# A change to a kernel

A Trainium2 kernel in raw Bass. Each change is traced through the code before it is run; then its result is given, and at the end why.

## The inputs

From the reference program:

~~~python
D_MODEL = 1024
BATCH = 1
SEQ = 256
DEPTH = 1
GRID_W = 64
CTX_LEN = 256
RMS_EPS = 1e-6
N_MOD = 6
NA_HEADS = 8
NA_HEAD_DIM = 64
NA_WIDTH = NA_HEADS * NA_HEAD_DIM
WIN_ROWS = 8
WIN_COLS = 16
NA_QCB = 16
NA_KCB = 32
HG_HEADS = 4
HG_DK = 128
HG_DV = 128
HG_KEY_WIDTH = HG_HEADS * HG_DK
HG_WIDTH = HG_HEADS * HG_DV
HG_CHUNK = 64
GQA_Q_HEADS = 8
GQA_KV_HEADS = 2
GQA_HEAD_DIM = 64
GQA_Q_WIDTH = GQA_Q_HEADS * GQA_HEAD_DIM
GQA_KV_WIDTH = GQA_KV_HEADS * GQA_HEAD_DIM
GQA_BLOCK = 128
ROPE_THETA = 10000.0
N_BRANCHES = 3
BRANCH_W = 512
N_GROUPS = 4
EXPERTS_PER_GROUP = 4
N_EXPERTS = N_GROUPS * EXPERTS_PER_GROUP
TOP_K = 2
EXPERT_HIDDEN = 512
IN_SPLITS = (NA_WIDTH, NA_WIDTH, NA_WIDTH,
             HG_KEY_WIDTH, HG_KEY_WIDTH, HG_KEY_WIDTH, HG_WIDTH, HG_WIDTH,
             GQA_Q_WIDTH, GQA_KV_WIDTH, GQA_KV_WIDTH,
             D_MODEL, D_MODEL, D_MODEL)
kernel_name = 'hybrid_na_hgrn2_gqa_hmoe_dit'
_drawn_inputs = setup_inputs
def setup_inputs(seed: int = 0) -> dict:
    key = jax.random.key(seed)
    ks = iter(jax.random.split(key, 32))
    d = D_MODEL
    def nrm(shape, s):
        return jax.random.normal(next(ks), shape, jnp.float32) * s
    return {
        'x': nrm((BATCH, SEQ, d), 1.0),
        'c': nrm((BATCH, d), 1.0),
        'ctx': nrm((BATCH, CTX_LEN, d), 1.0),
        'c_ctx': nrm((d,), 1.0),
        'w_ada': nrm((DEPTH, d, N_MOD * d), 0.5 * d ** -0.5),
        'b_ada': nrm((DEPTH, N_MOD * d), 0.02),
        'g_mix': 1.0 + nrm((DEPTH, d), 0.1),
        'g_ffn': 1.0 + nrm((DEPTH, d), 0.1),
        'w_in': nrm((DEPTH, d, IN_COLS), d ** -0.5),
        'na_rpb': nrm((DEPTH, NA_HEADS, 2 * WIN_ROWS - 1, 2 * WIN_COLS - 1), 0.1),
        'hg_lb_logits': nrm((DEPTH, 2, HG_KEY_WIDTH), 1.0),
        'hg_norm_g': 1.0 + nrm((DEPTH, HG_DV), 0.1),
        'gqa_qnorm_g': 1.0 + nrm((DEPTH, GQA_HEAD_DIM), 0.1),
        'gqa_knorm_g': 1.0 + nrm((DEPTH, GQA_HEAD_DIM), 0.1),
        'w_branch': nrm((DEPTH, N_BRANCHES, BRANCH_W, d), BRANCH_W ** -0.5),
        'w_out': nrm((DEPTH, d, d), d ** -0.5),
        'w_group_router': nrm((DEPTH, d, N_GROUPS), d ** -0.5),
        'b_group_router': nrm((DEPTH, N_GROUPS), 0.01),
        'w_expert_router': nrm((DEPTH, d, N_EXPERTS), d ** -0.5),
        'b_expert_router': nrm((DEPTH, N_EXPERTS), 0.01),
        'w_exp_gate': nrm((DEPTH, N_EXPERTS, d, EXPERT_HIDDEN), d ** -0.5),
        'w_exp_up': nrm((DEPTH, N_EXPERTS, d, EXPERT_HIDDEN), d ** -0.5),
        'w_exp_down': nrm((DEPTH, N_EXPERTS, EXPERT_HIDDEN, d), EXPERT_HIDDEN ** -0.5),
        'g_final': 1.0 + nrm((d,), 0.1),
    }
def setup_inputs(seed=0):
    import zlib
    import numpy as np
    out = dict(_drawn_inputs(seed))
    spreads = {}
    factors = {'b_ada': 3.642,
     'g_mix': 2.972,
     'na_rpb': 8.0,
     'hg_norm_g': 4.031,
     'gqa_qnorm_g': 8.0,
     'gqa_knorm_g': 8.0,
     'b_group_router': 53.874,
     'b_expert_router': 64.0,
     'g_ffn': 4.481}
    for name, (base, spread) in spreads.items():
        noise = np.random.default_rng([zlib.crc32(name.encode()), seed]).standard_normal(out[name].shape)
        drawn = base * np.exp(spread * noise) if base else spread * noise
        out[name] = jnp.asarray(drawn.astype(out[name].dtype))
    for name, factor in factors.items():
        out[name] = (out[name] * factor).astype(out[name].dtype)
    return out
~~~

## The kernel

This version passes the check below. Parts that the changes do not touch are left out, as marked.

~~~python
import numpy as np
import concourse.bass as bass
from concourse import mybir
from concourse.alu_op_type import AluOpType as ALU
from contextlib import ExitStack
F32 = mybir.dt.float32
I32 = mybir.dt.int32
I8 = mybir.dt.int8
ACT = mybir.ActivationFunctionType
AX = mybir.AxisListType
P = 128
D = 1024
KD = D // P
L = 256
NT = L // P
GRID = 64
ROWS = L // GRID
WR, WC = 8, 16
HD = 64
NH = 8
HGH = 4
NE = 16
NG = 4
EPG = NE // NG
# ... lines 25 to 27 left out
CAP = 64
PAIRS = NE // 2
# ... lines 30 to 32 left out
NEG = -1e30
RB = ROWS + 2
ROUTES = NG + NE
# ... lines 36 to 40 left out
SLOT = 4096
# ... lines 42 to 44 left out
LAST = PAIRS - 1
STORED = LAST * P
# ... lines 47 to 50 left out
MIX_K = KD // MIXES
# ... lines 52 to 68 left out
ROW_GROUPS = (4, 5, 10, 11)
# ... lines 70 to 100 left out
def build(nc, d):
    ctx = ExitStack()
    with ctx:
        TOTAL = 56451
        sb = ctx.enter_context(nc.sbuf_tensor("sb", [P, TOTAL], F32))
        banks = [ctx.enter_context(nc.psum_tensor(f"bank{i}", [P, 512], F32)) for i in range(8)]
# ... lines 107 to 109 left out
        pv_bank = banks[7]
        route_bank = (banks[7], banks[6])
        def at(start, *dims):
            n = int(np.prod(dims))
            v = sb[:, start:start + n]
            if len(dims) == 2:
                v = v.rearrange("p (a b) -> p a b", b=dims[1])
            if len(dims) == 3:
                v = v.rearrange("p (a b c) -> p a b c", b=dims[1], c=dims[2])
            return v
# ... lines 120 to 126 left out
        X = at(A0 + 9216, 8, L)
# ... lines 128 to 145 left out
        C0 = F0 + 8192
        rstd_row = at(C0, 512)
        QR = at(C0 + 1024, 4, L)
        row5 = at(C0 + 1024, D)
        v_hg = at(C0 + 2048, 4, 512)
        x_nat = at(C0 + 2048, NT, D)
        ada_rows = at(C0 + 2048, 2, 512)
        AT = at(C0 + 4096, 4, 512)
# ... lines 154 to 163 left out
        y_sb = at(C0 + 7168, D)
# ... lines 165 to 174 left out
        S_now = [at(C0 + 12288 + 256 * i, NT, P) for i in range(2)]
        y_back = at(5 * SLOT, 2 * NT, D)
        acc, sq_out = at(6 * SLOT, NT, D), (at(6 * SLOT + 2048, 1024), at(6 * SLOT + 3072, 1024))
        normed, xg, g_last = at(7 * SLOT, NT, D), at(7 * SLOT + 2048, NT, 512), at(7 * SLOT + 3072, D)
# ... lines 179 to 181 left out
        def keep(n, *dims):
            v = at(pos[0], *dims) if dims else at(pos[0], n)
            pos[0] += n
            assert pos[0] <= TOTAL, pos[0]
            return v
        small = keep(SMALL)
        def sm(name):
            o, dims = SM[name]
            return small[:, o:o + int(np.prod(dims))] if len(dims) == 1 else at(E0 + o, *dims)
        ident, ones, slots_iota = sm("ident"), sm("ones"), sm("iota")
# ... lines 192 to 209 left out
        r_all = keep(2 * ROUTES, NT, ROUTES)
        r_gm, r_gs, r_sm = keep(2), keep(2), keep(2)
        r_m1, r_m2, r_w1, r_w2, r_d = keep(2), keep(2), keep(2), keep(2), keep(2)
        r_const = keep(ROUTES)
        x1_part, x1_bias = keep(4), keep(2)
# ... lines 215 to 230 stand in the diff
        ada_sum.update({6: at(C0 + 11264, 512), 7: at(C0 + 11776, 512), 8: at(C0 + 12288, 512),
                        9: quarter[:, 0:512]})
        places = [slot[s][:, 2048 * h:2048 * h + 2048] for s in RING_SLOTS for h in range(2)]
        places = [[p[:, 512 * b:512 * b + 512] for b in range(4)]
                  for p in places + [spare.rearrange("p t d -> p (t d)"), tables_half]]
# ... lines 236 to 242 stand in the diff
            return ctx.enter_context(nc.semaphore(name))
        x_in = [sem(f"x_in{i}") for i in range(4)]
# ... lines 245 to 247 left out
        sq_by = {"act": sem("sq_by_act"), "dve": sem("sq_by_dve")}
        c_in, small_in, bias_in, masks_in, xnat_in, glast_in = [sem(n) for n in (
# ... lines 250 to 256 stand in the diff
        out_by = {"act": sem("fill_out_act"), "dve": sem("fill_out_dve")}
        shared_ready, shared_out = sem("shared_ready"), sem("shared_out")
# ... lines 259 to 273 left out
        x1_ready, x1_sum, x1_root, xn_ready = sem("x1_ready"), sem("x1_sum"), sem("x1_root"), sem("xn_ready")
        x1_bias_ready, x1_rec = sem("x1_bias_ready"), sem("x1_rec")
        xT_ready = sem("xT_ready")
        xT_out = {"act": sem("xT_out_act"), "dve": sem("xT_out_dve")}
        shift_ready, shift_sum, const_ready = sem("shift_ready"), sem("shift_sum"), sem("const_ready")
# ... lines 279 to 287 stand in the diff
        y_stored, y_in = sem("y_stored"), [sem(f"y_in{i}") for i in range(2 * NT)]
        gather_ready, h_out = sem("gather_ready"), sem("h_out")
        gate_ready, up_ready, silu_ready = sem("gate_ready"), sem("up_ready"), sem("silu_ready")
        he_ready, turned, heT_ready = sem("he_ready"), sem("hidden_turned"), sem("heT_ready")
        down_ready, y_out = sem("down_ready"), sem("y_out")
# ... lines 293 to 295 left out
        xg_ready, stored = sem("xg_ready"), sem("stored")
        fin_by = {"act": sem("fin_ready_act"), "dve": sem("fin_ready_dve")}
        v_step, p_step, a_step = sem("vector_step"), sem("pool_step"), sem("scalar_step")
# ... lines 299 to 323 left out
        def _(sp):
# ... lines 325 to 347 left out
            for g in range(MIXES):
                sp.dma_start(ada_mix[g].rearrange("p a b -> p (a b)"), d["ada_mix"][g, :, :]).then_inc(mix_in[g], 16)
                cols = slice(1024 * g, 1024 * g + 1024)
# ... lines 351 to 354 left out
            for n, name in enumerate(FRONT):
# ... lines 356 to 365 left out
                cols = SLOT // 2 if name == "gkv" else SLOT
# ... lines 367 to 380 left out
                if name == "gate2":
                    sp.wait_ge(b_ready, 1)
                    sp.dma_start(b_rows, d["b_rows"][:, 0:2, :]).then_inc(brow_in, 16)
                    sp.dma_start(row5.rearrange("p (a b) -> p a b", a=2), d["b_rows"][:, 2:4, :]).then_inc(row5_in, 16)
                    sp.dma_start(x_nat, d["x_nat"]).then_inc(xnat_in, 16)
# ... lines 386 to 419 left out
            sp.wait_ge(up_ready, LAST)
# ... lines 421 to 423 left out
            with sp.If(n_pass > 1):
                with sp.Fori(1, n_pass) as p:
                    with sp.Fori(0, PAIRS) as j:
                        sp.wait_ge(down_ready, (p * PAIRS + j) * 2)
# ... lines 428 to 439 stand in the diff
            steps = [0]
            def link(ins):
                steps[0] += 1
                ins.then_inc(p_step, 1)
                pool.wait_ge(p_step, steps[0])
# ... lines 445 to 448 left out
                pool.tensor_tensor(c_, sm("cos"), gn, ALU.mult)
                last = pool.tensor_tensor(s_, sm("sin"), gs, ALU.mult)
# ... lines 451 to 494 left out
            for n in range(LAST):
                pool.wait_ge(token_rows_ready, 2 * n + 2)
                pool.wait_ge(y_out, 2 * n + 2)
                pool.indirect_dma_start(d["y_rows"][:, :], bass.IndirectOffsetOnAxis(token_rows[:, n:n + 1], 0), y_sb, None,
# ... lines 499 to 509 stand in the diff
        def _(act):
            act.dma_start(cvec, d["cvec"]).then_inc(c_in, 16)
# ... lines 512 to 521 left out
            act.activation(rstd_row, pv_bank[:, :], ACT.Sqrt, bias=sm("eps"), scale=1.0 / D).then_inc(rms_root, 1)
            for g in range(MIXES):
# ... lines 524 to 526 left out
                act.activation(ada_rows[:, g % 2, :], score[g % 2][:, :], ACT.Copy).then_inc(mix_out, 1)
            act.wait_ge(lb_in, 1)
            act.activation(lb_e, lb_e, ACT.Exp).then_inc(lb_ready, 1)
            def fill(n):
                name, i, who = FILLS[n]
                assert who == "act"
                ps = banks[BANK_OF[n]]
                act.wait_ge(fill_ready, n + 1)
                two = ps[:, :].rearrange("p (a b) -> p a b", a=2)
                done = out_by["act"]
                if name in ("ff", "fb"):
                    act.activation(forget[:, :, 4 * (name == "fb") + i, :], two, ACT.Sigmoid).then_inc(done, 1)
                elif name in ("hq", "hg"):
                    raw, sig = (QR, sig_q) if name == "hq" else (bT, sig_g)
                    act.activation(raw[:, 2 * i:2 * i + 2, :], two, ACT.Copy)
                    act.activation(sig[:, 2 * i:2 * i + 2, :], two, ACT.Sigmoid).then_inc(done, 1)
                elif name == "hi":
                    act.activation(v_hg[:, i, :], ps[:, :], ACT.Copy).then_inc(done, 1)
                elif name == "nk":
                    act.activation(na_k[:, i, :], ps[:, :], ACT.Copy).then_inc(done, 1)
                elif name == "nq":
                    act.activation(na_q[:, 2 * i:2 * i + 2, :], two, ACT.Copy, scale=QSCALE).then_inc(done, 1)
                elif name == "nv":
                    if i == 0:
                        act.wait_ge(silu_hg, 2)
                    act.activation(na_v[:, i, :], ps[:, :], ACT.Copy).then_inc(done, 1)
                elif name == "gq":
                    act.activation(gq[:, i, :], ps[:, :], ACT.Copy).then_inc(done, 1)
                elif name == "gkv":
                    act.activation(gkv[:, 2 * i:2 * i + 2, :], two, ACT.Copy).then_inc(done, 1)
                elif name[:4] == "gate":
                    c = 4 * int(name[4:]) + 2 * i
                    if c == 0:
                        act.wait_ge(shared_out, shared_no("s0", 1) + 1)
                    act.activation(gates[:, c:c + 2, :], two, ACT.Copy).then_inc(done, 1)
            def level_keys(v):
                m = 1 << (v - 1)
                act.wait_ge(xy_ready, v + 1)
                dst = k_level.rearrange("p h l -> p (h l)").rearrange("p (b s m) -> p b s m", s=2, m=m)
# ... lines 566 to 583 left out
            for i in range(STEPS):
# ... lines 585 to 592 left out
                if i == G_STEP:
                    act.wait_ge(g_sum, 1)
                    act.activation(g_ms, g_ms, ACT.Sqrt, bias=sm("eps"), scale=1.0 / HD).then_inc(g_root, 1)
# ... lines 596 to 600 left out
            for t in range(NT):
                for i in range(2):
                    u = 2 * t + i
                    cols = slice(512 * i, 512 * i + 512)
# ... lines 605 to 612 left out
                    if i == 0:
                        act.activation(x1_bias[:, t:t + 1], x1_part[:, u:u + 1], ACT.Identity, bias=sm("eps"),
                                       scale=1.0 / D).then_inc(x1_bias_ready, 1)
                act.wait_ge(x1_bias_ready, t + 1)
                act.activation(stat[:, t:t + 1], x1_part[:, u:u + 1], ACT.Sqrt, bias=x1_bias[:, t:t + 1],
                               scale=1.0 / D).then_inc(x1_root, 1)
            act.wait_ge(x1_rec, NT)
            act.wait_ge(xT_ready, 2 * NT)
            act.activation(x_nat[:, 1, :], x_nat[:, 1, :], ACT.Copy, scale=x1_inv[:, 1:2]).then_inc(xn_ready, 1)
            act.wait_ge(gexp_in, 1)
            act.activation(r_eg, r_eg, ACT.Exp).then_inc(gexp_out, 1)
            act.wait_ge(gexp_in, 2)
            act.activation(r_d, r_d, ACT.Exp).then_inc(gexp_out, 1)
            def pair(n):
                act.wait_ge(gate_ready, n + 1)
                act.wait_ge(he_ready, n)
                act.activation(sl, banks[2][:, :], ACT.Silu).then_inc(silu_ready, 1)
                act.wait_ge(turned, n + 1)
                act.wait_ge(down_ready, 2 * n)
# ... lines 632 to 641 stand in the diff
                u = 2 * i + t
                return act.activation(sq_out[i][:, 512 * t:512 * t + 512], acc[:, t, 512 * i:512 * i + 512], ACT.Square,
# ... lines 644 to 656 left out
            for t in range(NT):
# ... lines 658 to 661 left out
                act.activation(stat[:, 2 + t:3 + t], fin_part[:, NT + t:NT + t + 1], ACT.Sqrt, bias=fin_bias[:, t:t + 1],
                               scale=1.0 / D).then_inc(fin_root, 1)
            for t in range(NT):
                act.wait_ge(xg_ready, t + 1)
# ... lines 666 to 682 stand in the diff
                if i == 0:
                    take_slot(g)
                if name in ("fb", "nk"):
                    for k in range(KD):
                        ins = pe.matmul(ps[:, :], lhs(w, k, i * P), hT[:, k, :], start=(k == 0), stop=(k == KD - 1))
                elif name in ("hq", "hg", "nq") or name[:4] == "gate":
                    for c in range(2):
                        for k in range(KD):
                            ins = pe.matmul(ps[:, c * L:(c + 1) * L], lhs(w, k, (2 * i + c) * P), hT[:, k, 0:L],
                                            start=(k == 0), stop=(k == KD - 1))
                elif name in ("hi", "nv", "gq"):
                    for k in range(KD):
                        ins = pe.matmul(ps[:, :], hT[:, k, i * P:(i + 1) * P], w[:, k * 512:(k + 1) * 512],
                                        start=(k == 0), stop=(k == KD - 1))
                elif name == "gkv":
                    for c in range(2):
                        for k in range(KD):
                            t = 2 * i + c
                            ins = pe.matmul(ps[:, c * 256:(c + 1) * 256], hT[:, k, t * P:(t + 1) * P],
                                            w[:, k * 256:(k + 1) * 256], start=(k == 0), stop=(k == KD - 1))
                elif name[:2] == "br":
                    b = int(name[2])
                    src = (aT, bT, cT)[b]
                    for c in range(2):
                        for k in range(4):
# ... lines 708 to 718 stand in the diff
                    pe.sem_inc(w_used, 1)
            def take_shared(n):
# ... lines 721 to 767 left out
            def outputs():
                pe.wait_ge(xy_ready, LEVELS + 2)
                pe.wait_ge(shared_out, shared_no("lev8", 1) + 1)
                for i in range(2):
                    ps = take_shared(shared_no("o", i))
                    for hh in range(2):
                        h = 2 * i + hh
                        for t in range(NT):
                            o = ps[:, hh * L + t * P:hh * L + (t + 1) * P]
                            cols = slice(h * P, (h + 1) * P)
# ... lines 778 to 936 left out
            def keep_warm(n):
                for _ in range(n):
                    pe.matmul(banks[2][:, 0:256], ident, small[:, 0:256], start=True, stop=True)
# ... lines 940 to 949 left out
            def route(t, h):
                if t == 0 and h == 0:
                    pe.wait_ge(const_ready, 1)
                if t == 0:
                    pe.wait_ge(xT_out["dve"], h + 1)
                elif h == 0:
                    pe.wait_ge(xT_out["act"], 1)
                else:
                    pe.wait_ge(xT_out["dve"], 3)
                for c in range(4):
                    k = 4 * h + c
                    ins = pe.matmul(route_bank[t][:, 0:ROUTES], xT[t][h][:, c, :], sm("router")[:, k, 0:ROUTES],
                                    start=(k == 0), stop=(k == KD - 1))
# ... lines 963 to 990 stand in the diff
                    pe.wait_ge(h_out, 2 * n)
                for i in halves:
                    for c in range(4):
                        for t in range(NT):
                            ins = pe.matmul(banks[i][:, c * P:(c + 1) * P], x_nat[:, t, (4 * i + c) * P:(4 * i + c + 1) * P],
                                            S[:, t, :], start=(t == 0), stop=(t == NT - 1))
# ... lines 997 to 1006 stand in the diff
                return lambda k, e: places[(2 * (q + k // 4) + e) % LAP][k % 4]
            def whole(m, o=0):
                return lambda k, e: slot[PASS_SLOTS[m][e]][:, o + k * 512:o + (k + 1) * 512]
            def take_half(q):
# ... lines 1011 to 1018 stand in the diff
                        take_half(q + k // 4)
                    if n is not None and k % 4 == 0:
                        pe.wait_ge(h_out, 2 * n + (k // 4 + 1))
                    for e in range(2):
                        ins = pe.matmul(bank[e * CAP:(e + 1) * CAP, :], lhsT[:, k, e * CAP:(e + 1) * CAP], weights_at(k, e),
# ... lines 1024 to 1029 left out
            def gate(n, weights_at, q=None):
                pe.wait_ge(silu_ready, n)
                two_experts(banks[2], weights_at, KD, h_sb, q=q, n=n).then_inc(gate_ready, 1)
            def up(n, weights_at, q=None):
                pe.wait_ge(he_ready, n)
                two_experts(banks[3], weights_at, KD, h_sb, q=q).then_inc(up_ready, 1)
# ... lines 1036 to 1041 left out
            def down(n, i, weights_at, q=None):
                if i == 0:
                    pe.wait_ge(heT_ready, n + 1)
                    pe.wait_ge(y_out, 2 * n)
                two_experts(banks[4 + i], weights_at, KH, heT, q=q).then_inc(down_ready, 1)
            def turn_weighted(n):
                pe.wait_ge(weighted, n - (LAST - 1))
                pe.wait_ge(cutT_ready, n - LAST)
# ... lines 1050 to 1052 left out
            def scatter(n, halves=range(2)):
                pe.wait_ge(cutT_ready, n - (LAST - 1))
                for i in halves:
                    pe.wait_ge(y_out, 2 * n + (i + 1))
# ... lines 1057 to 1063 stand in the diff
                if n < LAST:
                    tokens_of_slots(n, S_now[n % 2])
                if n < LAST:
                    gather(n + 1, S_now[(n + 1) % 2], (0,))
# ... lines 1068 to 1077 left out
            with pe.If(n_pass > 1):
                with pe.Fori(1, n_pass) as p:
                    with pe.Fori(0, PAIRS) as j:
                        n = p * PAIRS + j
                        pe.wait_ge(scat_out, (n - LAST) * 4)
# ... lines 1083 to 1095 left out
        def _(dve):
            steps = [0]
            def link(ins):
                steps[0] += 1
                ins.then_inc(v_step, 1)
                dve.wait_ge(v_step, steps[0])
# ... lines 1102 to 1111 left out
            def add_ada(g):
                n = shared_no("ada", g)
                ps = shared_wait(n)
                if g in ROW_GROUPS:
# ... lines 1116 to 1118 left out
                    dst = row2[:, 512 * r:512 * r + 512]
                    dve.tensor_tensor(dst, ps[:, :], b_rows[:, r, :], ALU.add).then_inc(shared_out, 1)
                else:
                    parts, dst = ps[:, :].rearrange("p (c q) -> p c q", c=4), mod[:, 4 * g:4 * g + 4, 0]
# ... lines 1123 to 1125 left out
            for g in range(MIXES):
                ks = slice(MIX_K * g, MIX_K * g + MIX_K)
# ... lines 1128 to 1253 left out
                dve.scalar_tensor_tensor(out=bT, in0=o_sb, scalar=sm("hg_g"), in1=bT, op0=ALU.mult, op1=ALU.mult)\
# ... lines 1255 to 1285 left out
            def values_out(k):
                dve.wait_ge(pv_ready, 4 * (k + 1))
                dst = (aT if k < 2 else cT)[:, :, (k % 2) * P:(k % 2 + 1) * P]
# ... lines 1289 to 1314 left out
            link(dve.tensor_tensor(A_ffn, A_ffn, sm("g_ffn"), ALU.mult))
# ... lines 1316 to 1337 left out
            dve.tensor_tensor(r_const, r_const, sm("router_b"), ALU.add).then_inc(const_ready, 1)
            dve.wait_ge(xnat_in, 16)
            def residual(n):
                i, t = int(FILLS[n][0][3]), FILLS[n][1]
                cols = slice(512 * i, 512 * i + 512)
                dve.wait_ge(fill_ready, n + 1)
                dve.tensor_tensor(spare[:, t, cols], banks[BANK_OF[n]][:, :], row2[:, cols], ALU.mult).then_inc(dve_out, 1)
                dve.wait_ge(dve_out, emptied(n)[1])
                dve.tensor_tensor(x_nat[:, t, cols], x_nat[:, t, cols], spare[:, t, cols], ALU.add).then_inc(x1_ready, 1)
# ... lines 1347 to 1349 left out
            def rstd(t):
                dve.wait_ge(x1_root, t + 1)
                dve.reciprocal(x1_inv[:, t:t + 1], stat[:, t:t + 1]).then_inc(x1_rec, 1)
                dve.wait_ge(x1_rec, t + 1)
            def logits(t):
                dve.wait_ge(router_ready, t + 1)
                return dve.scalar_tensor_tensor(out=r_all[:, t, :], in0=route_bank[t][:, 0:ROUTES],
                                                scalar=x1_inv[:, t:t + 1], in1=r_const, op0=ALU.mult, op1=ALU.add)
            first_out = fill_no("out0")
# ... lines 1359 to 1412 stand in the diff
                link(dve.tensor_scalar(r_w1, r_d, 1.0, None, ALU.add))
                link(dve.tensor_tensor(r_w1, r_w1, r_gs, ALU.mult))
                link(dve.reciprocal(r_w1, r_w1))
                link(dve.tensor_tensor(r_w2, r_w1, r_d, ALU.mult))
            def weighted_choices():
                dve.tensor_tensor(oh1, oh1, wide(r_w1, NE), ALU.mult)
# ... lines 1419 to 1432 stand in the diff
                iota = slots_iota.unsqueeze(1).unsqueeze(1).broadcast_to([P, NT, 2, CAP])
                dve.tensor_tensor(dst.rearrange("p t (e c) -> p t e c", c=CAP), iota, experts_of(posm, j),
                                  ALU.is_equal).then_inc(cut_ready, 1)
            def weigh(src, n, j):
                dve.wait_ge(cut_ready, n + 1)
# ... lines 1438 to 1444 stand in the diff
                    dve.wait_ge(gather_ready, 2 * n + (i + 1))
                    for c in range(4):
                        k = 4 * i + c
                        ins = dve.tensor_scalar(h_sb[:, k, :], banks[i][:, c * P:(c + 1) * P], A_ffn[:, k:k + 1],
                                                mod[:, 3 * KD + k, 0:1], ALU.mult, ALU.add)
                    ins.then_inc(h_out, 1)
            def gated(n):
# ... lines 1452 to 1454 left out
                dve.tensor_tensor(he, sl, banks[3][:, :], ALU.mult).then_inc(he_ready, 1)
            def turned_out(n):
                dve.wait_ge(turn_ready, n - (LAST - 1))
                dve.tensor_copy(ST_now, banks[7][:, 0:NT * P].rearrange("p (t c) -> p t c", t=NT)).then_inc(cutT_ready, 1)
# ... lines 1459 to 1461 left out
            def scattered(n, halves=range(2)):
                for i in halves:
                    for t in range(NT):
                        dve.wait_ge(scat_ready, 4 * (n - LAST) + (2 * i + t + 1))
                        y = acc[:, t, 512 * i:512 * i + 512]
                        ins = dve.tensor_tensor(y, y, banks[(0, 1, 7, 2)[2 * i + t]][:, :], ALU.add)
# ... lines 1468 to 1476 stand in the diff
                    dve.wait_ge(y_stored, 16 * n)
# ... lines 1478 to 1495 stand in the diff
            dve.wait_ge(row5_in, 16)
            for i in range(2):
                dve.wait_ge(row5_ready, i + 1)
                part = row5[:, 512 * i:512 * i + 512]
                dve.tensor_tensor(part, part, banks[4 + i][:, :], ALU.add).then_inc(row5_out, 1)
# ... lines 1501 to 1513 left out
            for t in range(NT):
                dve.tensor_scalar(acc[:, t, :], x_nat[:, t, :], stat[:, t:t + 1], None, ALU.mult)
            dve.drain()
            dve.sem_inc(acc_ready, 1)
            gated(LAST)
# ... lines 1519 to 1526 stand in the diff
            dve.drain()
            scaled_tokens()
# ... lines 1529 to 1548 left out
            for t in range(NT):
# ... lines 1550 to 1552 left out
                dve.scalar_tensor_tensor(out=normed[:, t, 512:1024], in0=acc[:, t, 512:1024], scalar=stat[:, 2 + t:3 + t],
                                         in1=g_last[:, 512:1024], op0=ALU.mult, op1=ALU.mult).then_inc(fin_by["dve"], 1)
SM = {}
# ... lines 1556 to 1562 stand in the diff
    SMALL += int(np.prod(_dims))
SMALL_FIRST = SM["ones"][0]
def columns(v):
    return v.reshape(-1, P).T
def shape_constants():
    f = np.float32
    i = np.arange(P)
    rank = np.arange(NE, 0, -1, dtype=f)
# ... lines 1571 to 1575 left out
    cos = np.concatenate([np.cos(ang)] * 2, axis=-1).reshape(NT, P, HD).transpose(1, 0, 2)
    sin = np.concatenate([-np.sin(ang), np.sin(ang)], axis=-1).reshape(NT, P, HD).transpose(1, 0, 2)
    return {
        "ident": np.eye(P, dtype=f), "ones": np.ones((P, P), f),
        "upto": (i[:, None] <= i[None, :]).astype(f),
# ... lines 1581 to 1587 stand in the diff
    out = np.zeros((P, LEVELS - 1, P), np.int8)
    for v in range(LEVELS - 1):
# ... lines 1590 to 1594 left out
def bias_layout(rpb):
    col = np.arange(GRID)
# ... lines 1597 to 1612 left out
def kernel(**inputs):
# ... lines 1614 to 1619 left out
    part = {}
# ... lines 1621 to 1623 left out
        part[name] = w_in[:, at_:at_ + n]
# ... lines 1625 to 1684 left out
~~~

## The check

Each version is built for the chip and then run in the instruction-level simulator with its race detector on. The run must end, and the outputs must be finite and agree with the reference within bounds. A version can fail by a data race, a semaphore race, a deadlock, NaN or inf, wrong values, a read of memory that it has not written, or a refusal by the build. The simulator fills memory that was never written with NaN and refuses most reads of bytes that still belong to an earlier tile. The race detector takes semaphore waits and drains, with what follows from them, as order. Queue order serves between TensorE's matmuls and transposes, except in the row-tile case below; on another engine it does not order a compute instruction's write after an earlier compute instruction's read, whatever the distance. It also counts as data races, when nothing orders them, two engines on one PSUM bank and 32-partition quadrant, reads included; two matmuls from different row tiles of one tiling mode into one bank and quadrant; and two Pool instructions in which different Q7 cores both read or both write the same 16 partitions, the cores being counted from each operand's start partition. A wait on an engine's compute instruction covers its earlier compute instructions. Most reads of SBUF or PSUM bytes last written under another tensor's name are refused, padding included.

## Change 1, to the kernel above

~~~diff
--- before.py
+++ after.py
@@ -215,16 +215,15 @@
         r_t, r_sel, r_eg = keep(8, NT, NG), keep(8, NT, NG), keep(8, NT, NG)
         r_em, r_et = keep(32, NT, NE), keep(32, NT, NE)
         oh1, oh2 = keep(32, NT, NE), keep(32, NT, NE)
-        member, comb, posm = keep(32, NT, NE), keep(32, NT, NE), keep(32, NT, NE)
+        member, posm = keep(32, NT, NE), keep(32, NT, NE)
         count, over = keep(1), keep(3)
         passes_f = keep(1)
-        slot_of, slot_ok = keep(32, NT, NE), keep(4)
-        slot_at, slot_w = keep(4), keep(4)
+        slot_weight = keep(LAST)
         SW_now, ST_now = at(C0 + 6144, NT, P), at(C0 + 6144 + NT * P, NT, P)
         x1_inv = keep(2)
         spare = keep(NT * D, NT, D)
         xT = [[at(C0 + 6144, 4, P), at(C0 + 6656, 4, P)],
-              [at(C0 + 12288, 4, P), at(C0 + 5120, 4, P)]]
+              [at(C0 + 5632, 4, P), at(C0 + 5120, 4, P)]]
         ada_part = [spare[:, i, :] for i in range(2)]
         ada_sum = {g: at(F0 + 4096 + 512 * i, 512) for i, g in enumerate(ROW_GROUPS)}
         ada_sum.update({10: at(C0, 512), 11: at(C0 + 512, 512)})
@@ -236,7 +235,8 @@
         places.append([q[:, 512 * b:512 * b + 512] for q in (at(C0 + 4096, SLOT // 4), quarter) for b in range(2)])
         fin_part, fin_bias = keep(4), keep(2)
         token_rows = ctx.enter_context(nc.sbuf_tensor("token_rows", [P, LAST], I32))
-        token_of = keep(NT * NE, NT, NE)
+        token_weight = keep(2 * NT * NE, NT, 2 * NE)
+        token_of, comb = [token_weight.rearrange("p t (e k) -> p t e k", k=2)[:, :, :, k] for k in range(2)]
         masks = ctx.enter_context(nc.sbuf_tensor("masks", [P, LEVELS - 1, P], I8))
         passes = ctx.enter_context(nc.sbuf_tensor("passes", [1, 1], I32))
         def sem(name):
@@ -250,7 +250,7 @@
             "c_in", "small_in", "bias_in", "masks_in", "xnat_in", "glast_in")]
         w_in_ = [sem(f"weights_in{i}") for i in range(FSLOTS)]
         place_in = [sem(f"place_in{i}") for i in range(LAP)]
-        pass_in = [[sem(f"pass_in{m}{e}") for e in range(2)] for m in range(3)]
+        pass_in = [sem(f"pass_in{m}") for m in range(3)]
         w_used = sem("weights_used")
         ada_in, ada_part_used, ada_summed = [sem("ada_in0"), sem("ada_in1")], sem("ada_part_used"), sem("ada_summed")
         fill_ready = sem("fill_ready")
@@ -279,9 +279,10 @@
         router_ready, gexp_in, gexp_out = sem("router_ready"), sem("gexp_in"), sem("gexp_out")
         member_ready, pos_ready, passes_ready = sem("member_ready"), sem("pos_ready"), sem("passes_ready")
         choice_ready = sem("choice_ready")
+        first_cut, xn_first = sem("first_tile_cut"), sem("xn_first")
         token_of_ready, token_sum, token_rows_ready = sem("token_of_ready"), sem("token_sum"), sem("token_rows_ready")
         rows_cleared = sem("rows_cleared")
-        acc_ready, rows_weighted, pool_rows = sem("acc_ready"), sem("rows_weighted"), sem("pool_rows")
+        acc_ready, pool_rows = sem("acc_ready"), sem("pool_rows")
         cut_ready = sem("cut_for_gather")
         weighted, turn_ready, cutT_ready = sem("weighted_slots"), sem("slots_turned"), sem("cut_for_scatter")
         first_blocks_used, half_used = sem("first_blocks_used"), sem("half_used")
@@ -428,12 +429,11 @@
                         for m in range(3):
                             for e in range(2):
                                 sp.dma_start(slot[PASS_SLOTS[m][e]], d["expert_w"][bass.ds(j * 6 + (3 * e + m), 1), :, :]
-                                             .rearrange("a p n -> p (a n)")).then_inc(pass_in[m][e], 16)
-            for i in (1, 0):
-                for t in range(NT):
-                    cols = slice(512 * i, 512 * i + 512)
-                    sp.wait_ge(fin_by["act" if i == 0 else "dve"], t + 1)
-                    sp.dma_start(d["out"][t * P:t * P + P, cols], normed[:, t, cols]).then_inc(stored, 16)
+                                             .rearrange("a p n -> p (a n)")).then_inc(pass_in[m], 16)
+            for t, i in ((0, 1), (0, 0), (1, 1)):
+                cols = slice(512 * i, 512 * i + 512)
+                sp.wait_ge(fin_by["act" if i == 0 else "dve"], t + 1)
+                sp.dma_start(d["out"][t * P:t * P + P, cols], normed[:, t, cols]).then_inc(stored, 16)
             sp.wait_ge(stored, 16 * 2 * NT)
         @block.gpsimd
         def _(pool):
@@ -499,11 +499,11 @@
                                         bounds_check=2 * L - 1, oob_is_err=False).then_inc(y_stored, 16)
             pool.wait_ge(up_ready, LAST)
             pool.wait_ge(y_stored, 16 * LAST)
-            for q in range(2 * NT):
+            for q in (1, 0, NT, NT + 1):
                 pool.dma_start(y_back[:, q, :], d["y_rows"][q * P:q * P + P, :]).then_inc(y_in[q], 16)
             pool.wait_ge(acc_ready, 1)
             for q in (1, NT + 1):
-                pool.wait_ge(rows_weighted, q // NT + 1)
+                pool.wait_ge(y_in[q], 16)
                 pool.tensor_tensor(acc[:, 1, :], acc[:, 1, :], y_back[:, q, :], ALU.add).then_inc(pool_rows, 1)
                 pool.wait_ge(pool_rows, q // NT + 1)
         @block.scalar
@@ -632,10 +632,6 @@
                 act.activation(heT, banks[6][:, :].rearrange("p (a b) -> p a b", b=P), ACT.Copy).then_inc(heT_ready, 1)
             for n in range(PAIRS):
                 pair(n)
-            act.wait_ge(acc_ready, 1)
-            for q in (1, NT + 1):
-                act.wait_ge(y_in[q], 16)
-                act.activation(y_back[:, q, :], y_back[:, q, :], ACT.Copy, scale=slot_w[:, q:q + 1]).then_inc(rows_weighted, 1)
             act.wait_ge(passes_ready, 2)
             n_pass = act.value_load(passes[0:1, 0:1], min_val=1, max_val=MAXPASS)
             def squares(t, i):
@@ -666,17 +662,19 @@
                 act.wait_ge(fin_rec, t + 1)
                 act.activation(normed[:, t, 0:512], xg[:, t, :], ACT.Copy, scale=stat[:, 2 + t:3 + t])\
                    .then_inc(fin_by["act"], 1)
+            act.wait_ge(fin_by["act"], NT)
+            act.dma_start(d["out"][P:2 * P, 0:512], normed[:, 1, 0:512]).then_inc(stored, 16)
         @block.tensor
         def _(pe):
             def take_slot(n):
                 pe.wait_ge(w_in_[SLOT_OF[n]], 16 * len([m for m in earlier(n) + [n] if m]))
             def lhs(w, k, c, width=512):
                 return w[:, k * width + c:k * width + c + P]
-            def fill(n):
+            def fill(n, ks=range(KD)):
                 name, i, _ = FILLS[n]
                 ps = banks[BANK_OF[n]]
                 before = [m for m in range(n) if BANK_OF[m] == BANK_OF[n]]
-                if before:
+                if before and ks[0] == 0:
                     wait_emptied(pe, before[-1])
                 g = FRONT.index(name)
                 w = slot[SLOT_OF[g]]
@@ -708,11 +706,13 @@
                             ins = pe.matmul(ps[:, c * L:(c + 1) * L], lhs(w, k, (2 * i + c) * P, D), src[:, k, :],
                                             start=(k == 0), stop=(k == 3))
                 elif name[:3] == "out":
-                    for k in range(KD):
+                    for k in ks:
                         if name == "out0" and i == 0 and k % 2 == 0:
                             pe.wait_ge(out_by["dve"], 8 + k // 2 + 1)
                         ins = pe.matmul(ps[:, :], yT[:, k, i * P:(i + 1) * P], w[:, k * 512:(k + 1) * 512],
                                         start=(k == 0), stop=(k == KD - 1))
+                if ks[-1] < KD - 1:
+                    return
                 ins.then_inc(fill_ready, 1)
                 if name not in [f[0] for f in FILLS[n + 1:]]:
                     pe.wait_ge(fill_ready, n + 1)
@@ -963,28 +963,45 @@
                 if h == 1:
                     ins.then_inc(router_ready, 1)
             first_out = fill_no("out0")
-            for n in range(first_out, first_out + 3):
+            for n in range(first_out, first_out + 2):
                 fill(n)
+            fill(first_out + 2, range(0, 4))
             turn_tokens(0, 0)
             turn_tokens(0, 1)
-            fill(first_out + 3)
+            fill(first_out + 2, range(4, KD))
+            route(0, 0)
+            route(0, 1)
+            fill(first_out + 3, range(0, 6))
+            pe.wait_ge(member_ready, 1)
+            pe.matmul(pv_bank[:, 256:272], sm("upto"), member[:, 0, :], start=True, stop=True).then_inc(pos_ready, 1)
+            fill(first_out + 3, range(6, KD))
             turn_tokens(1, 0)
-            route(0, 0)
+            keep_warm(1)
             turn_tokens(1, 1)
-            route(0, 1)
             route(1, 0)
             route(1, 1)
             for i, g in enumerate(POOLED[LOOP_SUMS:]):
                 pe.wait_ge(ada_summed, LOOP_SUMS + i + 1)
                 pe.matmul(banks[4 + i][:, :], ones, ada_sum[g], start=True, stop=True).then_inc(row5_ready, 1)
-            keep_warm(2)
-            pe.wait_ge(member_ready, 1)
-            pe.matmul(pv_bank[:, 256:288], sm("upto"), member.rearrange("p t n -> p (t n)"), start=True, stop=False)
+            def gather_first(t):
+                for i in range(2):
+                    for c in range(4):
+                        ins = pe.matmul(banks[i][:, c * P:(c + 1) * P], x_nat[:, t, (4 * i + c) * P:(4 * i + c + 1) * P],
+                                        S_now[0][:, t, :], start=(t == 0 and c == 0), stop=(t == NT - 1 and c == 3))
+                    if t == NT - 1:
+                        ins.then_inc(gather_ready, 1)
+            pe.wait_ge(xn_first, 1)
+            pe.wait_ge(first_cut, 1)
+            gather_first(0)
+            pe.wait_ge(member_ready, 2)
+            pe.matmul(pv_bank[:, 272:288], sm("upto"), member[:, 1, :], start=True, stop=False)
             pe.matmul(pv_bank[:, 272:288], ones, member[:, 0, :], start=False, stop=True).then_inc(pos_ready, 1)
             for t in range(NT):
                 ins = pe.matmul(score[1][:, 288:304], ones, member[:, t, :], start=(t == 0), stop=(t == NT - 1))
             ins.then_inc(pos_ready, 1)
-            pe.wait_ge(xn_ready, NT)
+            pe.wait_ge(xn_ready, 1)
+            pe.wait_ge(cut_ready, 1)
+            gather_first(1)
             def gather(n, S, halves=range(2)):
                 if 0 in halves:
                     pe.wait_ge(cut_ready, n + 1)
@@ -997,10 +1014,11 @@
                     ins.then_inc(gather_ready, 1)
             def tokens_of_slots(n, S):
                 pe.wait_ge(token_of_ready, 1)
+                pe.wait_ge(choice_ready, 1)
                 if n:
                     pe.wait_ge(token_rows_ready, 2 * n)
                 for t in range(NT):
-                    ins = pe.matmul(banks[7][:, 384 + 2 * n:386 + 2 * n], S[:, t, :], token_of[:, t, 2 * n:2 * n + 2],
+                    ins = pe.matmul(banks[7][:, 384 + 4 * n:388 + 4 * n], S[:, t, :], token_weight[:, t, 4 * n:4 * n + 4],
                                     start=(t == 0), stop=(t == NT - 1))
                 ins.then_inc(token_sum, 1)
             def ring(q):
@@ -1011,8 +1029,7 @@
                 for u in (2 * q, 2 * q + 1):
                     pe.wait_ge(place_in[u % LAP], landed(u))
             def retake(m, n):
-                for e in range(2):
-                    pe.wait_ge(pass_in[m][e], n * 16 - 16 * LAST)
+                pe.wait_ge(pass_in[m], n * 32 - 32 * LAST)
             def two_experts(bank, weights_at, parts, lhsT, q=None, n=None):
                 for k in range(parts):
                     if q is not None and k % 4 == 0:
@@ -1057,7 +1074,6 @@
                     for t in range(NT):
                         pe.matmul(banks[(0, 1, 7, 2)[2 * i + t]][:, :], ST_now[:, t, :], y_sb[:, i * 512:(i + 1) * 512],
                                   start=True, stop=True).then_inc(scat_ready, 1)
-            gather(0, S_now[0])
             for n in range(PAIRS):
                 gate(n, ring(6 * n), 6 * n)
                 up(n, ring(6 * n + 2), 6 * n + 2)
@@ -1359,54 +1375,57 @@
             residual(first_out)
             residual(first_out + 1)
             rstd(0)
-            residual(first_out + 2)
             tokens_out(0, 0)
             tokens_out(0, 1)
+            residual(first_out + 2)
+            def first_best(dst, x, best, weight, tmp, tmp_max):
+                link(dve.scalar_tensor_tensor(out=tmp, in0=x, scalar=best, in1=weight, op0=ALU.is_equal, op1=ALU.mult))
+                link(dve.tensor_reduce(tmp_max, tmp, AX.X, ALU.max))
+                link(dve.tensor_scalar(dst, tmp, tmp_max, None, ALU.is_equal))
+            def choose(t):
+                col = slice(t, t + 1)
+                g, e, em = r_all[:, t, 0:NG], r_all[:, t, NG:ROUTES], r_em[:, t, :]
+                link(dve.tensor_reduce(r_gm[:, col], g, AX.X, ALU.max))
+                first_best(r_sel[:, t, :], g, r_gm[:, col], sm("rank")[:, NE - NG:NE], r_t[:, t, :], r_sm[:, col])
+                link(dve.tensor_scalar(r_t[:, t, :], r_sel[:, t, :], -1.0, -NEG, ALU.add, ALU.mult))
+                outside = r_t[:, t, :].unsqueeze(2).broadcast_to([P, NG, EPG])
+                link(dve.tensor_tensor(em.rearrange("p (g e) -> p g e", g=NG), e.rearrange("p (g e) -> p g e", g=NG),
+                                       outside, ALU.add))
+                link(dve.tensor_reduce(r_m1[:, col], em, AX.X, ALU.max))
+                first_best(oh1[:, t, :], em, r_m1[:, col], sm("rank"), r_et[:, t, :], r_sm[:, col])
+                link(dve.scalar_tensor_tensor(out=em, in0=oh1[:, t, :], scalar=3 * NEG, in1=em, op0=ALU.mult, op1=ALU.add))
+                link(dve.tensor_reduce(r_m2[:, col], em, AX.X, ALU.max))
+                first_best(oh2[:, t, :], em, r_m2[:, col], sm("rank"), r_et[:, t, :], r_sm[:, col])
+                dve.tensor_tensor(member[:, t, :], oh1[:, t, :], oh2[:, t, :], ALU.add).then_inc(member_ready, 1)
+            def positions(t):
+                dve.wait_ge(pos_ready, t + 1)
+                dve.wait_ge(member_ready, t + 1)
+                link(dve.tensor_tensor(posm[:, t, :], pv_bank[:, 256 + NE * t:256 + NE * t + NE], member[:, t, :], ALU.mult))
+            def cut_first(t):
+                return dve.tensor_tensor(S_now[0][:, t, :].rearrange("p (e c) -> p e c", c=CAP),
+                                         slots_iota.unsqueeze(1).broadcast_to([P, 2, CAP]),
+                                         posm[:, t, 0:2].unsqueeze(2).broadcast_to([P, 2, CAP]), ALU.is_equal)
+            def wide(v, n):
+                return v.unsqueeze(2).broadcast_to([P, NT, n])
+            dve.wait_ge(const_ready, 1)
+            link(logits(0))
+            choose(0)
+            dve.tensor_scalar(x_nat[:, 0, :], x_nat[:, 0, :], x1_inv[:, 0:1], None, ALU.mult).then_inc(xn_first, 1)
+            positions(0)
+            cut_first(0).then_inc(first_cut, 1)
             residual(first_out + 3)
-            dve.tensor_scalar(x_nat[:, 0, :], x_nat[:, 0, :], x1_inv[:, 0:1], None, ALU.mult).then_inc(xn_ready, 1)
             tokens_out(1, 1)
             rstd(1)
-            dve.wait_ge(const_ready, 1)
-            logits(0)
             link(logits(1))
-            def wide(v, n):
-                return v.unsqueeze(2).broadcast_to([P, NT, n])
-            def first_best(dst, x, best, weight, tmp, tmp_max, n):
-                for t in range(NT):
-                    ins = dve.scalar_tensor_tensor(out=tmp[:, t, :], in0=x[:, t, :], scalar=best[:, t:t + 1], in1=weight,
-                                                   op0=ALU.is_equal, op1=ALU.mult)
-                link(ins)
-                link(dve.tensor_reduce(tmp_max, tmp, AX.X, ALU.max))
-                link(dve.tensor_tensor(dst, tmp, wide(tmp_max, n), ALU.is_equal))
-            r_g, r_e = r_all[:, :, 0:NG], r_all[:, :, NG:ROUTES]
-            link(dve.tensor_reduce(r_gm, r_g, AX.X, ALU.max))
-            dve.tensor_tensor(r_eg, r_g, wide(r_gm, NG), ALU.subtract).then_inc(gexp_in, 1)
-            first_best(r_sel, r_g, r_gm, sm("rank")[:, NE - NG:NE], r_t, r_sm, NG)
-            link(dve.tensor_scalar(r_t, r_sel, -1.0, -NEG, ALU.add, ALU.mult))
-            outside = r_t.unsqueeze(3).broadcast_to([P, NT, NG, EPG])
-            link(dve.tensor_tensor(r_em.rearrange("p t (g e) -> p t g e", g=NG), r_e.rearrange("p t (g e) -> p t g e", g=NG),
-                                   outside, ALU.add))
-            link(dve.tensor_reduce(r_m1, r_em, AX.X, ALU.max))
-            first_best(oh1, r_em, r_m1, sm("rank"), r_et, r_sm, NE)
-            link(dve.scalar_tensor_tensor(out=r_em, in0=oh1, scalar=3 * NEG, in1=r_em, op0=ALU.mult, op1=ALU.add))
-            link(dve.tensor_reduce(r_m2, r_em, AX.X, ALU.max))
+            choose(1)
+            dve.tensor_tensor(r_eg, r_all[:, :, 0:NG], wide(r_gm, NG), ALU.subtract).then_inc(gexp_in, 1)
             dve.tensor_tensor(r_d, r_m2, r_m1, ALU.subtract).then_inc(gexp_in, 1)
-            first_best(oh2, r_em, r_m2, sm("rank"), r_et, r_sm, NE)
-            dve.tensor_tensor(member, oh1, oh2, ALU.add).then_inc(member_ready, 1)
+            positions(1)
+            cut_first(1).then_inc(cut_ready, 1)
             def choices():
-                for j, oh in enumerate((oh1, oh2)):
-                    link(dve.tensor_tensor(r_et, oh, slot_of, ALU.mult))
-                    link(dve.tensor_reduce(slot_at[:, NT * j:NT * j + NT], r_et, AX.X, ALU.add))
-                    link(dve.tensor_tensor(r_et, oh, posm, ALU.mult))
-                    link(dve.tensor_reduce(slot_ok[:, NT * j:NT * j + NT], r_et, AX.X, ALU.add))
-                link(dve.tensor_scalar(slot_ok, slot_ok, float(CAP + 1), None, ALU.is_lt))
-                link(dve.tensor_scalar(slot_w, slot_at, float(STORED), None, ALU.is_lt))
-                link(dve.tensor_tensor(slot_ok, slot_ok, slot_w, ALU.mult))
                 dve.scalar_tensor_tensor(out=token_of, in0=oh2, scalar=float(L),
                                          in1=sm("token").unsqueeze(2).broadcast_to([P, NT, NE]), op0=ALU.mult, op1=ALU.add)\
                    .then_inc(token_of_ready, 1)
-                link(dve.tensor_tensor(slot_w[:, 0:NT], slot_ok[:, 0:NT], r_w1, ALU.mult))
-                link(dve.tensor_tensor(slot_w[:, NT:2 * NT], slot_ok[:, NT:2 * NT], r_w2, ALU.mult))
             def weights():
                 dve.wait_ge(gexp_out, 2)
                 link(dve.tensor_reduce(r_gs, r_eg, AX.X, ALU.add))
@@ -1419,14 +1438,11 @@
                 link(dve.tensor_tensor(oh2, oh2, wide(r_w2, NE), ALU.mult))
                 dve.tensor_tensor(comb, oh1, oh2, ALU.add).then_inc(choice_ready, 1)
             def count_passes():
-                dve.wait_ge(pos_ready, 2)
+                dve.wait_ge(pos_ready, NT + 1)
                 link(dve.tensor_reduce(count, score[1][:, 288:304], AX.X, ALU.max))
                 link(dve.tensor_scalar(over, sm("limits"), count, None, ALU.is_lt))
                 link(dve.tensor_reduce(passes_f, over, AX.X, ALU.add))
                 dve.tensor_scalar(passes[0:1, 0:1], passes_f[0:1, :], 1.0, None, ALU.add).then_inc(passes_ready, 2)
-            dve.wait_ge(pos_ready, 1)
-            dve.wait_ge(member_ready, 1)
-            link(dve.tensor_tensor(posm, pv_bank[:, 256:288].rearrange("p (t n) -> p t n", t=NT), member, ALU.mult))
             def experts_of(v, j):
                 return v[:, :, bass.ds(2 * j, 2)].unsqueeze(3).broadcast_to([P, NT, 2, CAP])
             def select(dst, j):
@@ -1438,7 +1454,6 @@
                 dve.tensor_tensor(SW_now.rearrange("p t (e c) -> p t e c", c=CAP),
                                   src.rearrange("p t (e c) -> p t e c", c=CAP), experts_of(comb, j), ALU.mult)\
                    .then_inc(weighted, 1)
-            select(S_now[0], 0)
             def modulate(n):
                 dve.wait_ge(up_ready, n)
                 for i in range(2):
@@ -1468,9 +1483,14 @@
                         ins.then_inc(scat_out, 1)
             def rows_of_tokens(n):
                 dve.wait_ge(token_sum, n + 1)
-                for e in range(2):
-                    part = slice(e * CAP, (e + 1) * CAP)
-                    dve.tensor_scalar(token_rows[part, n:n + 1], banks[7][part, 384 + 2 * n + e:385 + 2 * n + e], 1024.0, None,
+                halves = [slice(e * CAP, (e + 1) * CAP) for e in range(2)]
+                for e, part in enumerate(halves):
+                    o = 385 + 4 * n + 2 * e
+                    ins = dve.tensor_copy(slot_weight[part, n:n + 1], banks[7][part, o:o + 1])
+                link(ins)
+                for e, part in enumerate(halves):
+                    o = 384 + 4 * n + 2 * e
+                    dve.tensor_scalar(token_rows[part, n:n + 1], banks[7][part, o:o + 1], 1024.0, None,
                                       ALU.add).then_inc(token_rows_ready, 1)
             def experts_out(n, halves=range(2)):
                 if isinstance(n, int):
@@ -1478,18 +1498,21 @@
                 for i in halves:
                     dve.wait_ge(down_ready, 2 * n + (i + 1))
                     cols = slice(512 * i, 512 * i + 512)
-                    dve.tensor_tensor(y_sb[:, cols], banks[4 + i][:, :], row5[:, cols], ALU.mult).then_inc(y_out, 1)
+                    if isinstance(n, int) and n < LAST:
+                        ins = dve.scalar_tensor_tensor(out=y_sb[:, cols], in0=banks[4 + i][:, :], scalar=slot_weight[:, n:n + 1],
+                                                       in1=row5[:, cols], op0=ALU.mult, op1=ALU.mult)
+                    else:
+                        ins = dve.tensor_tensor(y_sb[:, cols], banks[4 + i][:, :], row5[:, cols], ALU.mult)
+                    ins.then_inc(y_out, 1)
             def gathered_back(q):
                 dve.wait_ge(y_in[q], 16)
                 t = q % NT
-                dve.scalar_tensor_tensor(out=acc[:, t, :], in0=y_back[:, q, :], scalar=slot_w[:, q:q + 1],
-                                         in1=acc[:, t, :], op0=ALU.mult, op1=ALU.add)
+                dve.tensor_tensor(acc[:, t, :], acc[:, t, :], y_back[:, q, :], ALU.add)
                 dve.drain()
             select(S_now[1], 1)
             weights()
             modulate(0)
             count_passes()
-            link(dve.tensor_tensor(slot_of, posm, sm("first_slot").unsqueeze(1).broadcast_to([P, NT, NE]), ALU.add))
             choices()
             weighted_choices()
             dve.wait_ge(choice_ready, 1)
@@ -1519,8 +1542,8 @@
             turned_out(LAST)
             experts_out(LAST, (0,))
             gathered_back(0)
+            gathered_back(NT)
             experts_out(LAST, (1,))
-            gathered_back(NT)
             dve.wait_ge(pool_rows, 2)
             scattered(LAST)
             dve.wait_ge(glast_in, 16)
@@ -1556,7 +1579,7 @@
 SMALL = 0
 for _name, *_dims in (("ident", P), ("eps", 1), ("b_ada", 48), ("g_mix", KD),
                       ("ones", P), ("upto", P), ("iota", CAP), ("limits", MAXPASS - 1),
-                      ("rank", NE), ("first_slot", NE), ("token", NT), ("g_ffn", KD), ("lb", 8), ("hg_g", 1),
+                      ("rank", NE), ("token", NT), ("g_ffn", KD), ("lb", 8), ("hg_g", 1),
                       ("router_b", ROUTES), ("gqn", HD), ("gqn_swapped", HD), ("gkn", HD), ("gkn_swapped", HD),
                       ("router", KD, 32), ("cos", NT, HD), ("sin", NT, HD)):
     SM[_name] = (SMALL, _dims)
@@ -1581,7 +1604,7 @@
         "iota": np.tile(np.arange(1, CAP + 1, dtype=f), (P, 1)),
         "eps": np.full((P, 1), EPS, f),
         "limits": np.tile(np.arange(1, MAXPASS, dtype=f) * CAP, (P, 1)),
-        "rank": np.tile(rank, (P, 1)), "first_slot": np.tile(np.arange(NE, dtype=f) * CAP - 1, (P, 1)), "token": (i[:, None] + P * np.arange(NT)[None, :] - 1024).astype(f), "cos": cos.astype(f), "sin": sin.astype(f),
+        "rank": np.tile(rank, (P, 1)), "token": (i[:, None] + P * np.arange(NT)[None, :] - 1024).astype(f), "cos": cos.astype(f), "sin": sin.astype(f),
     }
 def level_masks():
     i = np.arange(P)
~~~

### Trace

1. Hunks in order.
- Keeps: `member`, `posm` stay. `slot_of`, `slot_ok`, `slot_at`, `slot_w` go, `slot_weight` (7 columns) comes, and `xT[1][0]` moves to C0+5632.
- `token_weight` [P, 2, 32] holds `token_of` and `comb` interleaved.
- `pass_in[m]` is one semaphore for two DMAs.
- New `first_cut`, `xn_first`; `rows_weighted` goes.
- SP: three output DMAs; ACT issues the fourth.
- Pool: `y_back` order changes, and it waits on `y_in` directly.
- ACT: row weighting removed.
- PE: `fill` takes `ks`; fills, turns, routes and position matmuls are interleaved; `gather_first`; four-column `tokens_of_slots`.
- DVE: per-tile `choose`, `positions`, `cut_first`; shorter `choices`; weights applied in `experts_out`; plain adds in `gathered_back`.
- Constants: `first_slot` removed.

2. Space. Removed: `comb` 32, `slot_of` 32, `slot_ok` 4, `slot_at` and `slot_w` 8, `first_slot` 16, together 92 columns. Added: 7 for `slot_weight` and 32 more for the token pair. The net is 53 columns fewer, so the `TOTAL` assert is not approached.

3. `xT[1][0]` covers C0+5632..6143. `xT[1][1]` is 5120..5631, `xT[0][0]` starts at 6144, and the appended place uses 4096..5119. They are disjoint. The move frees C0+12288 for `S_now[0]`, which is now cut while tile 1 is still being turned.

4. `pass_in[m]`: the first pass block has n=8 and `n * 32 - 32 * LAST` = 256-224 = 32, so both DMAs are complete; n=9 asks 64. SP waits `down_ready` at `(p * PAIRS + j) * 2` before issuing the next block, so later increments cannot fill an earlier wait.

5. `stored`: SP adds 48 and ACT adds 16, and SP waits 64. ACT waits `fin_by["act"]` at 2 before its DMA of `normed[:, 1, 0:512]`. This balances.

6. Pool: `y_back[:, 1, :]` waits `y_in[1]`, `y_back[:, 3, :]` waits `y_in[3]`. The accumulator adds are chained by `pool_rows`. DVE's adds touch tile 0 only until `pool_rows` reaches 2. Order exists.

7. Bank 7 is used by `route_bank[0]` and by positions. `link(logits(0))` completes the DVE read before `member_ready` reaches 1, and PE waits for that before writing 256:272. The next write, 272:288, waits `first_cut`, which follows the linked `positions(0)`. `positions(1)` then waits `pos_ready` 2. The count takes increment 3, and `count_passes` waits `NT + 1` = 3. All three increments are PE's, in order.

8. Does `gather_first(0)` strike banks 0 and 1 while a fill is being read? PE has passed `route(1, 1)`, which waits `xT_out["dve"]` at 3; that increment is `tokens_out(1, 1)`, issued after `residual(first_out + 3)`. The residuals are covered. Only t=0, c=0 has `start`. By the Trainium skill's PSUM page this clears the bank's bits, so c=1..3 overwrite; t=1 then accumulates. The left-out `score` lines hide which bank takes the count. The old gather filled banks 0 and 1 completely before the count was read, so the count cannot be in either.

9. `keep_warm(1)` writes bank 2 between the tile 1 turns. `BANK_OF` and the turn banks are left out, so whether bank 2 is then being read cannot be decided.

10. `xn_ready` now comes from ACT alone: PE waits 1. `x_nat[:, 0, :]` is scaled after `rstd(0)` (ACT's squares are done) and after `tokens_out(0, 1)` (the turns are done). PE waits `xn_first`.

11. `choose(0)`: each of `r_gm`, `r_t`, `r_sm`, `r_sel`, `em`, `oh1`, `r_m2` and `oh2` is written under `link` before it is read. The unlinked `member` write is met by `member_ready` in `positions`. `choose(1)` uses other columns. `r_eg` and `r_d` read linked maxima.

12. `choices()` had two kinds of statement: linked ones and one unlinked. What follows the unlinked one now? It is
`dve.scalar_tensor_tensor(out=token_of, in0=oh2, scalar=float(L), ...).then_inc(token_of_ready, 1)`
and the function ends. Before, two linked `slot_w` multiplications came after it, and each `link` makes DVE wait on `v_step`, covering earlier DVE instructions.

13. The caller runs `count_passes()`, `choices()`, `weighted_choices()` directly. The latter begins with `dve.tensor_tensor(oh1, oh1, wide(r_w1, NE), ALU.mult)`, with no wait, then `link(dve.tensor_tensor(oh2, oh2, wide(r_w2, NE), ALU.mult))`. The link's wait stands after the `oh2` write. DVE's stream is thus: read `oh2` (token_of), write `oh1`, write `oh2`. No `wait_ge` or `drain` lies between.

14. Does something else order them? `token_of_ready` is waited by PE in `tokens_of_slots`, and nothing brings that back to DVE before the `oh2` write. The last wait before the read is the link inside `count_passes` (`passes_f`), which is too early. `weights()` ran earlier still. The two accesses cover the same 32 columns on all partitions. The check says queue order on this engine does not order a write after an earlier read, whatever the distance. The `oh1` write is safe, since its earlier readers are covered by later links. The `oh2` pair is unordered on every schedule. Finding: a data race.

15. Remaining places. `tokens_of_slots(n)` writes bank 7 columns 384+4n..387+4n; for n=6 this is 408..411, within the bank, and slice 4n:4n+4 is experts 2n and 2n+1. It waits `choice_ready`, so `comb` exists. `rows_of_tokens` copies columns 385 and 387 to `slot_weight`, links, then reads 384 and 386. The `[P, 1]` scalar in `experts_out` follows that link. The operands are legal: one PSUM tensor plus SBUF.

16. Weighing. The semaphore counts balance and the PSUM accesses that can be seen are ordered; bank 2 stays open. The removed `slot_w` links were what separated the `token_of` read of `oh2` from its in-place rewrite. No loop count or branch avoids that pair, and it stands in the straight-line part of the DVE stream. The forecast is a data race on `oh2`, with values probably still correct.

Verdict before the run: it fails with a data race (chance of passing: 6 in 100).

### Result

The version passed the check. It also gave the right result on a Trainium2 chip.

## Why change 1 passed

A near version failed with a data race:

~~~text
PsumBankConflict: PSUM bank conflict (core 0): PE WRITE(bank7) and the earlier DVE READ(bank7) both use PSUM bank 7, partitions 64-95, and nothing orders them: the earlier instruction is DVE instruction #403 and engine PE is only synchronized with DVE instructions through #402.
Prior Instruction I-4346 : DVE TensorCopy out=[dt.float32@sb_set+3666715:[[56451, 64], [1, 1]]] in=[dt.float32@bank7_set+33155:[[512, 64], [1, 1]]]  update:S[vector_step]++1
[cut]
~~~

From that version to this one:

~~~diff
--- before.py
+++ after.py
@@ -1484,11 +1484,13 @@
             def rows_of_tokens(n):
                 dve.wait_ge(token_sum, n + 1)
-                for e in range(2):
-                    part = slice(e * CAP, (e + 1) * CAP)
+                halves = [slice(e * CAP, (e + 1) * CAP) for e in range(2)]
+                for e, part in enumerate(halves):
+                    o = 385 + 4 * n + 2 * e
+                    ins = dve.tensor_copy(slot_weight[part, n:n + 1], banks[7][part, o:o + 1])
+                link(ins)
+                for e, part in enumerate(halves):
                     o = 384 + 4 * n + 2 * e
                     dve.tensor_scalar(token_rows[part, n:n + 1], banks[7][part, o:o + 1], 1024.0, None,
                                       ALU.add).then_inc(token_rows_ready, 1)
-                    ins = dve.tensor_copy(slot_weight[part, n:n + 1], banks[7][part, o + 1:o + 2])
-                link(ins)
             def experts_out(n, halves=range(2)):
                 if isinstance(n, int):
~~~

The place that broke in the near version is the reuse of bank 7 in `rows_of_tokens`. Of the waits inside PE's next `tokens_of_slots`, only `pe.wait_ge(token_rows_ready, 2 * n)` follows the previous pair's reads of the bank; the other two ask for a count of 1 that is reached once.

In the near version the copy to `slot_weight` stood after the `token_rows` write that increments this semaphore. The copy for `e=0` was covered by the `e=1` increment, but the copy for `e=1` had nothing after it that PE waited on before it wrote the bank again. The message fits: the DVE TensorCopy starts at element 33155 = 64 × 512 + 387, which is column `385 + 4 * n + 2 * e` with n=0, e=1. It is instruction #403, and PE is synchronized only through #402. The PE instruction is not named; likely it is the matmul of `tokens_of_slots(1)`.

Here both copies and `link(ins)` come before both increments of `token_rows_ready`. By the check's rule that a wait on an engine's compute instruction covers its earlier compute instructions, PE's wait now covers all four reads of the bank. The same `link` orders the `slot_weight` writes before `experts_out` reads them as a scalar.

The trace in hindsight. Step 14 went wrong: "The `oh2` pair is unordered on every schedule. Finding: a data race." The printed lines do show no wait between the `token_of` read of `oh2` and `link(dve.tensor_tensor(oh2, oh2, wide(r_w2, NE), ALU.mult))`. The check's stated rule would call that a race, yet the run reported none, so rule and result disagree here. One possible reason, not run, is that the in-place write also reads `oh2` and so replaces the earlier read in the detector's record. The trace assumed the sentence reached this form without testing it. For the chip, the Trainium skill's PSUM page gives VectorE a strict FIFO queue, and its VectorE page warns of stale reads after a write, not of this order; the chip's result was right.

Step 15 went over `tokens_of_slots` and `rows_of_tokens` but checked only the columns, the `choice_ready` wait, the link before the scalar is read, and the operands. It never asked which increment frees bank 7 for PE, though `pe.wait_ge(token_rows_ready, 2 * n)` and the order of copy and increment are printed.

To carry over. When a second read of a PSUM bank is added beside one that signals the bank's writer, check that every read stands before the last increment the writer waits on. A same-engine write after a read in an in-place operation deserves less certainty than this forecast gave it.
